# A change to a kernel

A Trainium2 kernel in raw Bass. Each change is traced through the code before it is run; then its result is given, and at the end why.

## The inputs

From the reference program:

~~~python
D_MODEL = 1024
BATCH = 1
SEQ = 1024
DEPTH = 1
CTX_LEN = 256
GRID_W = 64
N_MOD = 6
EPS = 1e-6
GLA_HEADS = 4
GLA_DK = 64
GLA_DV = 128
GLA_LR = 16
GLA_TAU = 16.0
GLA_CHUNK = 64
ML_HEADS = 4
ML_DH = 128
ML_CHUNK = 64
CONV_K = 3
N_GROUPS = 4
EXP_PER_GROUP = 8
N_EXPERTS = N_GROUPS * EXP_PER_GROUP
TOP_K = 2
D_EXPERT = 512
MOE_BLOCK = 128
GLA_QK_W = GLA_HEADS * GLA_DK
GLA_V_W = GLA_HEADS * GLA_DV
ML_W = ML_HEADS * ML_DH
MIX_W = GLA_V_W + ML_W
IN_SPLITS = (GLA_QK_W, GLA_QK_W, GLA_V_W, GLA_V_W, 2 * GLA_LR, 2 * ML_W, ML_W, ML_W, 2 * ML_HEADS, 2 * ML_HEADS)
IN_W = sum(IN_SPLITS)
MIX_WIDTH = 512
N_BRANCH = 4
MLA_HEADS = 8
QK_NOPE = 64
QK_ROPE = 32
V_HEAD = 64
Q_LORA = 384
KV_LORA = 256
ROPE_THETA = 10000.0
Q_BLOCK = 128
POOL_WINDOWS = (2, 4, 8, 16)
POOL_GROUP = MIX_WIDTH // 4
SSD_HEADS = 8
SSD_HEADDIM = 64
SSD_GROUPS = 2
SSD_STATE = 64
SSD_CHUNK = 128
CONV_WIDTH = 4
SSD_XBC = SSD_HEADS * SSD_HEADDIM + 2 * SSD_GROUPS * SSD_STATE
LRU_BLOCKS = 8
def setup_inputs(seed=0):
    out = dict(first_inputs(seed))
    for name, value in second_inputs(seed + 1).items():
        if name != "x":
            out[name + "_2"] = value
    return out
def setup_inputs(seed=0):
    import zlib
    import numpy as np
    out = dict(_drawn_inputs(seed))
    spreads = {}
    factors = {'ml_conv_b': 8.0,
     'ml_i_b': 8.0,
     'ml_norm_g': 3.014,
     'router_group_b': 3.49,
     'router_expert_b': 4.253,
     'q_norm_2': 8.0,
     'kv_norm_2': 8.0,
     'ssd_conv_b_2': 48.168,
     'ssd_d_2': 39.336,
     'lru_conv_b_2': 12.986,
     'lru_b_a_2': 200.0,
     'lru_b_i_2': 64.0,
     'g_ple_2': 200.0,
     'pool_scale_2': 5.961,
     'ssd_dt_bias_2': 64.0,
     'ssd_a_log_2': 8.0,
     'ssd_norm_2': 8.0,
     'lru_w_a_2': 2.925,
     'g_mlp_2': 3.628}
    for name, (base, spread) in spreads.items():
        noise = np.random.default_rng([zlib.crc32(name.encode()), seed]).standard_normal(out[name].shape)
        drawn = base * np.exp(spread * noise) if base else spread * noise
        out[name] = __import__('jax').numpy.asarray(drawn.astype(out[name].dtype))
    for name, factor in factors.items():
        out[name] = (out[name] * factor).astype(out[name].dtype)
    return out
~~~

## The kernel

This version passes the check below. Parts that the changes do not touch are left out, as marked.

~~~python
import math
from contextlib import ExitStack
import numpy as np
import concourse.bass as bass
from concourse import mybir
F32 = mybir.dt.float32
I32 = mybir.dt.int32
F32R = mybir.dt.float32r
U32 = mybir.dt.uint32
ALU = mybir.AluOpType
ACT = mybir.ActivationFunctionType
AX = mybir.AxisListType
P = 128
D = 1024
KD = D // P
SEQ, CTX = 1024, 256
# ... lines 17 to 19 left out
NCC, NCX = CTX // CH, SEQ // CH
NCH = NCC + NCX
GRID_W = 64
NEG = -1e30
BANK = 512
NE, NG, EG, DE = 32, 4, 8, 512
SLOT = 128
NBLK = SEQ * 2 // SLOT + NE
class Stage:
    def __init__(self, nc, name):
        self.nc, self.name, self.stack, self.used = nc, name, ExitStack(), []
# ... lines 31 to 39 left out
    def ps(self, name, shape=(P, BANK)):
        return self.stack.enter_context(self.nc.psum_tensor(f"{self.name}_{name}", list(shape), F32))
    def sem(self, name):
        self.used.append(self.nc.alloc_semaphore(f"{self.name}_{name}"))
        return self.used[-1]
    def sems(self, name, n):
        return [self.sem(f"{name}{i}") for i in range(n)]
class Steps:
    def __init__(self, eng, sem, n=0):
        self.eng, self.sem, self.n = eng, sem, n
    def then(self, ins):
        ins.then_inc(self.sem, 1)
        self.n = self.n + 1
        self.eng.wait_ge(self.sem, self.n)
def chunks_of(total, step=BANK):
    return [(a, min(step, total - a)) for a in range(0, total, step)]
def load(nc, name, pairs):
    with Stage(nc, name) as s:
        loaded = s.sem("loaded")
        with nc.Block() as block:
            @block.sync
            def _(sp):
                for dst, src in pairs:
                    sp.dma_start(dst, src).then_inc(loaded, 16)
                sp.wait_ge(loaded, 16 * len(pairs))
def product3(nc, out, w, x, first, last):
    nc.tensor.matmul(out, w[0], x[0], start=first, stop=False)
    nc.tensor.matmul(out, w[0], x[1], start=False, stop=False)
    return nc.tensor.matmul(out, w[1], x[0], start=False, stop=last)
# ... lines 69 to 74 left out
        self.low = [s.sb(f"low{j}", [P, size], F32R) for j in range(2)]
        self.w_in, self.rounded, self.split, self.used = s.sems("w_in", 2), s.sem("rounded"), s.sems("split", 2), s.sems("used", 2)
    def load(self, sp):
        with sp.Fori(0, self.turns // 2) as i:
            for j in range(2):
                sp.wait_ge(self.split[j], i)
                sp.dma_start(self.raw[j][:], self.w[i * 2 + j]).then_inc(self.w_in[j], 16)
# ... lines 82 to 92 left out
    def tile(self, j, k):
        return self.high[j][:, k * P:(k + 1) * P], self.low[j][:, k * P:(k + 1) * P]
GLA_H, GLA_DK, GLA_DV, LR = 4, 64, 128, 16
ML_H, ML_D = 4, 128
# ... lines 97 to 104 left out
        self.nc, self.A, self.C, self.h, self.mod = nc, A, C, (hh, hl), C["mod"]
        self.cs, self.bias = s.sb("cs", [P, KD, 2]), s.sb("bias", [P, 6 * KD])
# ... lines 107 to 111 left out
        self.pm, self.ps, self.slab = banks[0], banks[1:4], banks[4:8]
        self.x_in, self.w_in, self.low = s.sems("h_x_in", 3), s.sems("h_w_in", self.RING), s.sems("h_low", 2)
# ... lines 114 to 116 left out
        self.moved, self.turned = s.sem("h_moved"), s.sem("h_turned")
# ... lines 118 to 132 left out
        S = self.nc.scalar
# ... lines 134 to 172 left out
        V, st = self.nc.vector, Steps(dve, self.own)
# ... lines 174 to 221 left out
    def ready(self, pe, i):
        for x in range(2):
            pe.wait_ge(self.low[x], KD // 2 * (i + 1))
# ... lines 225 to 229 left out
        self.nc, self.A, self.R, self.h, self.banks = nc, A, R, (hh, hl), banks
# ... lines 231 to 233 left out
        self.raw, self.high, self.low = ([s.sb(f"{n}{j}", [P, D], dt) for j in range(2)] for n, dt in (("raw", F32), ("high", F32R), ("low", F32R)))
        self.one, self.ob = s.sb("one", [P, 1]), [s.sb(f"ob{j}", [P, BANK]) for j in range(3)]
        self.filled, self.begun, self.taken, self.rounded, self.turned, self.placed = (
            s.sem("z_" + n) for n in ("filled", "begun", "taken", "rounded", "turned", "placed"))
        self.w_in, self.split, self.used, self.stored = s.sems("w_in", 2), s.sems("split", 2), s.sems("used", 2), s.sems("z_stored", 3)
# ... lines 239 to 249 left out
    def load(self, sp, n):
        if n >= N_Z + 2:
            sp.wait_ge(self.modulated, 2 * (n - N_Z - 1))
        elif n >= 2:
            sp.wait_ge(self.split[n % 2], n // 2)
        sp.dma_start(self.raw[n % 2][:], self.A["w_in_s"][n] if n < N_Z else self.rest(n - N_Z)).then_inc(self.w_in[n % 2], 16)
# ... lines 256 to 317 left out
    def take(self, act, count, to=None):
        S = self.nc.scalar
# ... lines 320 to 362 left out
        self.nc, self.A, self.R, self.w, self.b = nc, A, R, w, b
# ... lines 364 to 366 left out
        self.consts, self.zeroed, self.summed, self.own, self.gated, self.stored = (
            s.sem("c_" + n) for n in ("consts", "zeroed", "summed", "own", "gated", "stored"))
        self.steps = 0
    def load(self, sp):
        for dst, src in ((self.w, "conv_w"), (self.b, "conv_b")):
            sp.dma_start(dst[:], self.A[src]).then_inc(self.consts, 16)
# ... lines 373 to 381 left out
        r0, r1 = (lo - CTX) // GRID_W, (a + m - CTX) // GRID_W
# ... lines 383 to 385 left out
        V, j, rows = self.nc.vector, n % 2, self.ROWS
        st = Steps(dve, self.own, self.steps)
# ... lines 388 to 408 left out
    def constants(s):
        return (s.sb("fac", [P, NCH, 2, 2, 3]), s.sb("up", [P, 2, P]), s.sb("upb", [P, 4]), s.sb("f", [P, 3, NCH]),
                s.sb("cv_w", [P, GridConv.TILES, 9]), s.sb("cv_b", [P, GridConv.TILES]))
    def __init__(self, nc, s, q, A, R, Z, pa, pk, pst, C, constants):
        self.nc, self.A, self.R, self.Z, self.pa, self.pk, self.pst, self.C = nc, A, R, Z, pa, pk, pst, C
# ... lines 414 to 436 left out
    def load(self, sp):
        for dst, src in ((self.up[:], self.A["gla_up_w"]), (self.upb[:], self.A["gla_up_b"])):
            sp.dma_start(dst, src).then_inc(self.got, 16)
        self.conv.load(sp)
# ... lines 441 to 445 left out
        V, st = self.nc.vector, Steps(dve, self.own)
# ... lines 447 to 486 left out
        S, u = self.nc.scalar, self.u
# ... lines 488 to 492 left out
        S, g, u, f = self.nc.scalar, self.g, self.u, self.f
# ... lines 494 to 547 left out
        V = self.nc.vector
        st = Steps(dve, self.own, self.done + 3 * n)
# ... lines 550 to 562 left out
        for half in range(2):
# ... lines 564 to 591 left out
class Memory:
    W = ML_D + 1
    def __init__(self, nc, s, q, A, R, Z, banks, C, earlier):
        self.nc, self.A, self.R, self.Z, self.C, self.earlier = nc, A, R, Z, C, earlier
        self.X, self.Q, self.EQ, self.EX = banks[0:4:2], banks[1:4:2], banks[4], banks[5]
        self.banks = [banks[0], banks[1], banks[4]]
# ... lines 598 to 609 left out
        (self.zeroed, self.got, self.exped, self.rows, self.turned, self.own, self.read, self.in_, self.start, self.o_done, self.den_read, self.stepped, self.updated) = (
            s.sem("m_" + n) for n in ("zeroed", "got", "exped", "rows", "turned", "own", "read", "in", "start", "o_done", "den_read", "stepped", "updated"))
        self.decayed, self.fourth, self.given = s.sem("m_decayed"), s.sem("m_fourth"), s.sem("m_given")
        self.rows_up, self.args, self.exps, self.qk_done, self.kt_done, self.q_in, self.weighed, self.kw_done, self.gave, self.arg_own, self.stored = (
            s.sems("m_" + n, 2) for n in ("rows_up", "args", "exps", "qk_done", "kt_done", "q_in", "weighed", "kw_done", "gave", "arg_own", "stored"))
# ... lines 615 to 625 left out
        V, st = self.nc.vector, Steps(dve, self.own)
        ig, fg, t, unit = self.ig, self.fg, self.t, self.unit
# ... lines 628 to 659 left out
        S = self.nc.scalar
# ... lines 661 to 666 left out
        S = self.nc.scalar
# ... lines 668 to 730 left out
        S, Z = self.nc.scalar, self.Z
# ... lines 732 to 748 left out
    def vector(self, dve):
        V, H, W = self.nc.vector, ML_H, self.W
# ... lines 751 to 754 left out
        scale = ML_D ** -0.5
# ... lines 756 to 759 left out
        st = Steps(dve, self.own, self.steps)
# ... lines 761 to 774 left out
                    st.then(V.tensor_tensor(self.arg[d][:], self.arg[d][:], self.C["cut"][:, d].unsqueeze(1).broadcast_to([P, H, CH]), ALU.min))
# ... lines 776 to 821 left out
def first_scans(nc, A, R, mod, C):
    with Stage(nc, "zs") as s:
# ... lines 824 to 827 left out
        constants = Linear.constants(s)
# ... lines 829 to 834 left out
        turned = [pst[:, 0], pst[:, 1]]
# ... lines 836 to 955 left out
class Bridge:
    H, NO, NW, NB, NT, NU = 8, 3, 3, 2, 3, 2 * KD
    def __init__(self, nc, A, R, C):
        self.nc, self.A, self.R, self.C, self.mod = nc, A, R, C, C["mod"]
# ... lines 960 to 969 left out
        self.raw_in, self.x_in = m.sems("raw_in", 3), m.sems("x_in", 2)
# ... lines 971 to 980 left out
        self.x1 = [s.sb(f"x1{j}", [P, BANK]) for j in range(self.NT)]
# ... lines 982 to 993 left out
        self.banks, self.lb, self.sm = [s.ps(f"b{j}") for j in range(self.NB)], s.ps("lb"), s.ps("sm")
# ... lines 995 to 1005 left out
    def half(self, c):
        return slice(c * BANK, (c + 1) * BANK)
    def sums_up_to(self, u):
        return (KD - 1) * (u // KD) + u % KD
    def load(self, sp):
        A, R = self.A, self.R
# ... lines 1012 to 1026 left out
        def residual(u):
            if u >= self.NT:
                sp.wait_ge(self.x1_out[u % self.NT], 16 * (u // self.NT))
                sp.wait_ge(self.x1_sq, u - self.NT + 1)
            sp.dma_start(self.x1[u % self.NT][:], A["xT"][:, u % KD, self.half(u // KD)]).then_inc(self.x1_in[u % self.NT], 16)
# ... lines 1032 to 1075 left out
    def gpsimd(self, pool):
        G = self.nc.gpsimd
        def gains(c):
# ... lines 1079 to 1081 left out
        def low(u):
            pool.wait_ge(self.w_high, u + 1)
            if u >= self.NW:
                pool.wait_ge(self.used, u - self.NW + 1)
            G.tensor_tensor(self.wl[u % self.NW][:], self.wraw[u % 2][:], self.wh[u % self.NW][:].bitcast(F32), ALU.subtract).then_inc(self.split, 1)
# ... lines 1087 to 1111 left out
    def tensor(self, pe):
        T, C, mod = self.nc.tensor, self.C, self.mod
        E = NG + NE
        def turn(c):
            pe.wait_ge(self.normed, c + 1)
            if c >= 2:
                pe.wait_ge(self.gated, c - 1)
            for n in range(KD):
                mm = T.transpose(self.pt[c % 2][:, n // 4, n % 4 * CH:(n % 4 + 1) * CH], self.y[c % 2][:, n * CH:(n + 1) * CH], C["ident"][:])
            mm.then_inc(self.turned, 1)
        def unit(u):
# ... lines 1123 to 1129 left out
            cut, j = self.half(u // KD), u % self.NW
# ... lines 1131 to 1134 left out
        def spread():
            pe.wait_ge(self.left, NCX)
            for k in range(KD):
                mm = T.matmul(self.pt[0][:, k // 4, k % 4 * P:(k % 4 + 1) * P], mod[:, 3 * KD + k, 0:1].broadcast_to([P, P]), C["ident"][:], start=True, stop=True)
            mm.then_inc(self.spread, 1)
# ... lines 1140 to 1223 left out
    def scalar(self, act):
        S = self.nc.scalar
        def square(c):
            act.wait_ge(self.added, c + 1)
            S.activation(self.out[c % self.NO][:, 1], self.out[c % self.NO][:, 0], ACT.Square).then_inc(self.squared, 1)
# ... lines 1229 to 1239 left out
        def round_(c):
            act.wait_ge(self.gated, c + 1)
            S.activation(self.mixh[:, :, c * CH:(c + 1) * CH], self.t[c % 2][:], ACT.Copy).then_inc(self.rounded, 1)
# ... lines 1243 to 1251 left out
        def squared(u):
# ... lines 1253 to 1351 left out
    def vector(self, dve):
        V, mod, H = self.nc.vector, self.mod, self.H
        st = Steps(dve, self.own)
# ... lines 1355 to 1363 left out
        def bias():
            dve.wait_ge(self.biased, 1)
            V.tensor_tensor(self.rb[:], self.banks[1][:, 0:NG + NE], self.rb[:], ALU.add).then_inc(self.bias_read, 1)
        def add(c):
            o = self.out[c % self.NO]
            dve.wait_ge(self.o_in[c], 32)
            V.tensor_tensor(o[:, 0], o[:, 0], o[:, 1], ALU.add).then_inc(self.added, 1)
# ... lines 1371 to 1389 left out
        def low(c):
            at = slice(c * CH, (c + 1) * CH)
            dve.wait_ge(self.rounded, c + 1)
            V.tensor_tensor(self.mixl[:, :, at], self.t[c % 2][:], self.mixh[:, :, at].bitcast(F32), ALU.subtract).then_inc(self.left, 1)
        def x1(u):
# ... lines 1395 to 1404 left out
        def mean(c):
            r = self.rc[:, 4 * c:4 * c + 4]
            dve.wait_ge(self.summed, c + 1)
            V.tensor_scalar(r, self.sm[:, 0:4], 1.0 / D, EPS, ALU.mult, ALU.add).then_inc(self.x_meant, 1)
            dve.wait_ge(self.x_rooted, c + 1)
            V.reciprocal(r, r).then_inc(self.x_inverted, 1)
# ... lines 1411 to 1457 left out
        def weigh(c):
            s, wt = slice(4 * c, 4 * c + 4), self.C["wt"]
            dve.wait_ge(self.soft, c + 1)
            st.then(V.tensor_reduce(self.gs[:, s], self.e5[:, s, 0:NG], AX.X, ALU.add))
            st.then(V.tensor_scalar(self.t8[:, s], self.e5[:, s, NG], 1.0, None, ALU.add))
            st.then(V.tensor_tensor(self.gs[:, s], self.gs[:, s], self.t8[:, s], ALU.mult))
            st.then(V.reciprocal(wt[:, s, 0], self.gs[:, s]))
            st.then(V.tensor_tensor(wt[:, s, 1], wt[:, s, 0], self.e5[:, s, NG], ALU.mult))
# ... lines 1466 to 1594 left out
def experts(nc, A, R, C, B):
    U = 4 * D
    with Stage(nc, "ex") as s:
        owner, pairs, raw_in, x_in = B.owner, B.pairs, B.raw_in, B.x_in
# ... lines 1599 to 1604 left out
        px, py, pg, pu, pt = s.ps("px", [P, 2 * BANK]), s.ps("py", [P, 2 * BANK]), s.ps("pg"), s.ps("pu"), s.ps("pt")
        carry = s.sb("carry", [P, 1])
        idx_in, scattered, stored = s.sem("idx_in"), s.sem("scattered"), s.sems("stored", 2)
        (carried, rounded, left, used, turned, xh_done, xl_done, silu, hid_done, h_turned, hh_done, hl_done, taken) = (s.sem(n) for n in (
            "carried", "rounded", "left", "used", "turned", "xh_done", "xl_done", "silu", "hid_done", "h_turned", "hh_done", "hl_done", "taken"))
        turn = lambda t: t.rearrange("p (k t) -> p k t", t=P)
        half = lambda t, x: t[:, x * 2 * D:(x + 1) * 2 * D]
        with nc.Block() as block:
# ... lines 1613 to 1615 left out
            def _(sp):
                def unit(m, slot, e, part):
                    if not isinstance(m, int) or m >= 3:
                        sp.wait_ge(left, m * 2 - 4)
                    sp.dma_start(raw[slot][:], A["expert_w"][e * 3 + part]).then_inc(raw_in[slot], 16)
# ... lines 1621 to 1657 left out
            def _(pe):
# ... lines 1659 to 1663 left out
                def up(u, out, start, j, halves=(0, 1)):
                    for x_ in halves:
                        pe.wait_ge(left, start + x_ + 1)
                        for k in range(4 * x_, 4 * x_ + 4):
                            cut = slice(k * DE, (k + 1) * DE)
# ... lines 1669 to 1679 left out
                with pe.Fori(0, n) as i:
                    for j in range(2):
# ... lines 1682 to 1692 left out
                        for x_ in range(2):
                            pe.wait_ge(left, b * 6 + (7 + x_))
                            for k in range(2 * x_, 2 * x_ + 2):
                                for g in range(2):
                                    cut = slice(k * D + g * BANK, k * D + (g + 1) * BANK)
# ... lines 1698 to 1750 left out
            def _(dve):
                V = nc.vector
                def low(u, slot, order, x_):
                    dve.wait_ge(rounded, order + 1)
                    V.tensor_tensor(half(wl[u], x_), half(raw[slot], x_), half(wh[u], x_).bitcast(F32), ALU.subtract).then_inc(left, 1)
# ... lines 1756 to 1764 left out
                with dve.Fori(0, n) as i:
                    for j in range(2):
# ... lines 1767 to 1774 left out
                        V.tensor_tensor(hl[:], turn(pt[:]), hh[:].bitcast(F32), ALU.subtract).then_inc(hl_done, 1)
# ... lines 1776 to 1779 left out
def first_block(nc, A, R, C):
    with Stage(nc, "b1") as s:
        mod = C["mod"]
        C["blanked"], C["cleared"] = s.sem("blanked"), s.sem("cleared")
        first_scans(nc, A, R, mod, C)
        with Stage(nc, "moe") as m:
            B = Bridge(nc, A, R, C)
# ... lines 1787 to 1790 left out
            with Stage(nc, "br") as s:
                B.room(s)
                with nc.Block() as block:
                    @block.sync
                    def _(sp):
                        B.load(sp)
# ... lines 1797 to 1809 left out
MH, NOPE, ROPE, VH = 8, 64, 32, 64
# ... lines 1811 to 1822 left out
class Join:
    NR = 3
    def __init__(self, nc, s, q, A, R, C, high, rest, gains, banks):
        self.nc, self.A, self.R, self.C, self.h, self.gains = nc, A, R, C, (high, rest), gains
        self.dest, self.wt, self.mod = C["dest"], C["wt"], C["mod"]
        self.x = q.sb("x", [P, KD, SEQ])
        self.r = [[q.sb(f"r{j}{k}", [P, D]) for k in range(2)] for j in range(self.NR)]
        self.y, self.sq = ([q.sb(f"{n}{j}", [P, D]) for j in range(2)] for n in ("y", "sq"))
        self.hy = [q.sb(f"hy{j}", [P, BANK]) for j in range(4)]
        self.gf, self.gg, self.w2 = q.sb("gf", [P, KD]), q.sb("gg", [P, KD]), q.sb("w2", [P, KD, 2])
# ... lines 1833 to 1851 stand in the diff
            sp.dma_start(self.R["xa"][k], self.x[:, k, :]).then_inc(self.stored, 16)
        self.over(sp)
    def over(self, eng):
        eng.wait_ge(self.stored, 16 * KD)
    def gather(self, pool, t):
        if t >= self.NR:
            pool.wait_ge(self.mixed, t - self.NR + 1)
        for k in range(2):
            self.nc.gpsimd.indirect_dma_start(out=self.r[t % self.NR][k][:], out_offset=None, in_=self.R["yrows"],
                                              in_offset=bass.IndirectOffsetOnAxis(ap=self.dest[:, t, k:k + 1], axis=0)).then_inc(self.got[t % self.NR], 16)
    def cut(self, c):
# ... lines 1863 to 1894 stand in the diff
                V.scalar_tensor_tensor(xs, self.pt[t % 2][k // 4][:, k % 4 * P:(k % 4 + 1) * P], self.mod[:, 5 * KD + k, 0:1], xs, ALU.mult, ALU.add).then_inc(self.added, 1)
        def mean(c):
            v, v2, ts = self.v[:, 4 * c:4 * c + 4], self.v2[:, 4 * c:4 * c + 4], self.ps[:, 8 * c:8 * c + 8].rearrange("p (t s) -> p t s", s=2)
            dve.wait_ge(self.summed, 4 * c + 4)
            V.tensor_scalar(v2, ts, 1.0 / D, None, ALU.mult).then_inc(self.meant, 1)
            dve.wait_ge(self.meant, 3 * c + 1)
            V.tensor_scalar(v[:, :, 0], v2[:, :, 0], EPS, None, ALU.add).then_inc(self.meant, 1)
            dve.wait_ge(self.meant, 3 * c + 2)
            V.scalar_tensor_tensor(v[:, :, 1], v[:, :, 0], EPS, v2[:, :, 1], ALU.mult, ALU.add).then_inc(self.meant, 1)
            dve.wait_ge(self.rooted, c + 1)
            V.reciprocal(v2, v).then_inc(self.inverted, 1)
        def scale(c, k):
# ... lines 1907 to 1934 stand in the diff
                x = self.x[:, k, self.cut(c)]
                ins = V.scalar_tensor_tensor(x, x, self.gf[:, k:k + 1], self.pf[c][:], ALU.mult, ALU.mult)
# ... lines 1937 to 1942 stand in the diff
                act.wait_ge(self.summed, t - 1)
            S.activation(self.sq[t % 2][:].rearrange("p (k t) -> p k t", t=P), self.x[:, :, t * P:(t + 1) * P], ACT.Square).then_inc(self.squared, 1)
        def root(c):
            act.wait_ge(self.meant, 3 * c + 3)
            S.activation(self.v[:, 4 * c:4 * c + 4], self.v[:, 4 * c:4 * c + 4], ACT.Sqrt).then_inc(self.rooted, 1)
# ... lines 1948 to 1967 stand in the diff
            if t >= 2:
                pe.wait_ge(self.added, KD * (t - 1))
            for k in range(KD):
                mm = T.transpose(self.pt[t % 2][k // 4][:, k % 4 * P:(k % 4 + 1) * P], self.y[t % 2][:, k * P:(k + 1) * P], C["ident"][:])
            mm.then_inc(self.turned, 1)
        def sums(t):
# ... lines 1974 to 1979 stand in the diff
        def spread(out, c, x):
            for t in range(4 * c, 4 * c + 4):
# ... lines 1982 to 2002 stand in the diff
        self.W = Weights(nc, s, A["w_ug"], D, N_UG)
        self.ob = [s.sb(f"ob{j}", [P, SEQ]) for j in range(2)]
        self.begun, self.taken, self.stored = s.sem("begun"), s.sem("u_taken"), s.sems("u_stored", 2)
        self.made = self.moved = 0
    def load(self, sp, n):
        if n < N_UG:
            if n >= 2:
                sp.wait_ge(self.W.split[n % 2], n // 2)
            sp.dma_start(self.W.raw[n % 2][:], self.W.w[n]).then_inc(self.W.w_in[n % 2], 16)
    def fill(self, pool):
        self.nc.gpsimd.memset(self.W.one[:], 1.0).then_inc(self.W.filled, 1)
    def halve(self, pool, n):
        W, g, j = self.W, self.nc.gpsimd, n % 2
        pool.wait_ge(W.filled, 1)
        pool.wait_ge(W.w_in[j], 16 * (n // 2 + 1))
        if n >= 2:
            pool.wait_ge(W.used[j], n // 2)
# ... lines 2020 to 2039 stand in the diff
            n, c = divmod(m, 2)
            if c:
                act.wait_ge(self.W.used[n % 2], n // 2 + 1)
            else:
                act.wait_ge(self.begun, n + 1)
# ... lines 2045 to 2054 left out
class Rope:
    def __init__(self, nc, s, A):
        self.nc, self.A = nc, A
        self.cos, self.sin, self.swap = s.sb("cos", [P, SEQ]), s.sb("sin", [P, SEQ]), s.sb("swap", [P, P])
        self.got, self.angled, self.own, self.done = s.sem("r_got"), s.sem("r_angled"), s.sem("r_own"), s.sem("r_done")
    def room(self, q):
        self.pos, self.inv = q.sb("pos", [P, SEQ], I32), q.sb("inv", [P, 1])
    def load(self, sp):
        sp.dma_start(self.pos[:], self.A["positions"].broadcast_to([P, SEQ])).then_inc(self.got, 16)
        sp.dma_start(self.inv[:], self.A["rope_inv"]).then_inc(self.got, 16)
        sp.dma_start(self.swap[:], self.A["swap"]).then_inc(self.got, 16)
    def vector(self, dve):
        V, st, cosf, sinf = self.nc.vector, Steps(dve, self.own), self.cos, self.sin
        dve.wait_ge(self.got, 48)
# ... lines 2069 to 2072 left out
        st.then(V.tensor_scalar(cosf[:], cosf[:], ROUND, None, ALU.subtract))
# ... lines 2074 to 2088 left out
class Recurrence:
    HALVES = 4
    def __init__(self, nc, s, q, A, R, F, banks):
        self.nc, self.A, self.R, self.F, self.ps = nc, A, R, F, banks
# ... lines 2093 to 2095 left out
        self.xc, self.r, self.it = ([q.sb(f"{n}{j}", [P, SEQ]) for j in range(2)] for n in ("xc", "r", "it"))
        self.wa, self.wi, self.cw = q.sb("wa", [P, 4, P]), q.sb("wi", [P, 4, P]), q.sb("cw", [P, 4, 4])
        self.cb, self.ba, self.bi, self.lam, self.sp8 = (q.sb(n, [P, 4]) for n in ("cb", "ba", "bi", "lam", "sp8"))
        (self.got, self.convd, self.summed, self.gated, self.ready, self.own, self.stored, self.done, self.act_own, self.gelued) = (
            s.sem("l_" + n) for n in ("got", "convd", "summed", "gated", "ready", "own", "stored", "done", "act_own", "gelued"))
        self.x_in, self.g_in = s.sem("l_x_in"), s.sem("l_g_in")
    def constants(self, sp):
        for p_, q_ in ((self.wa, "lru_w_a"), (self.wi, "lru_w_i"), (self.cw, "lru_conv_w"), (self.cb, "lru_conv_b"), (self.ba, "lru_b_a"),
                       (self.bi, "lru_b_i"), (self.lam, "lru_lambda")):
            sp.dma_start(p_[:], self.A[q_]).then_inc(self.got, 16)
    def load(self, sp, n):
        if n < 8:
            self.F.landed(sp, n)
            if n % 2:
                sp.wait_ge(self.g_in, 16 * (n // 2))
                sp.dma_start(self.g[n // 2][:], self.R["u"][n]).then_inc(self.g_in, 16)
            else:
                sp.wait_ge(self.x_in, 16 * (n // 2))
                sp.dma_start(self.x[n // 2][:, 3:], self.R["u"][n]).then_inc(self.x_in, 16)
    def vector(self, dve):
        V, st = self.nc.vector, Steps(dve, self.own)
# ... lines 2117 to 2146 left out
    def tensor(self, pe):
        self.F.multiply(pe, 4)
        for n in range(4):
            pe.wait_ge(self.convd, n + 1)
            if n:
                pe.wait_ge(self.gated, 4 * n)
            for c in range(4):
                w = self.wa if c < 2 else self.wi
                self.nc.tensor.matmul(self.ps[c][:], w[:, n, :], self.xc[n % 2][:, c % 2 * BANK:(c % 2 + 1) * BANK], start=True, stop=True).then_inc(self.summed, 1)
            self.F.multiply(pe, self.HALVES)
    def scalar(self, act):
        S, a, t, sp8 = self.nc.scalar, self.a, self.t, self.sp8
# ... lines 2159 to 2188 left out
class Pooling:
    def __init__(self, nc, s, q, A, R, F, banks, buf):
        self.nc, self.A, self.R, self.F, self.ps, self.buf = nc, A, R, F, banks, buf
# ... lines 2192 to 2194 left out
        self.got, self.u_in, self.pooled, self.summed, self.own, self.moved = (
            s.sem("p_" + n) for n in ("got", "u_in", "pooled", "summed", "own", "moved"))
        self.stored = s.sems("p_stored", 2)
    def constants(self, sp):
        for a, b in ((self.inv[:], self.A["pool_inv"].rearrange("(o g) t -> o g t", o=1).broadcast_to([P, 4, PAD])),
                     (self.w[:], self.A["w_pool"]), (self.sc[:], self.A["pool_scale"])):
            sp.dma_start(a, b).then_inc(self.got, 16)
    def load(self, sp, n):
        if U_POOL <= n < U_POOL + 4:
            self.F.landed(sp, n)
            sp.wait_ge(self.u_in, 16 * (n - U_POOL))
            sp.dma_start(self.u[:, n - U_POOL, PAD:], self.R["u"][n]).then_inc(self.u_in, 16)
# ... lines 2207 to 2222 left out
    def tensor(self, pe):
        self.F.multiply(pe, 4)
        for g in range(4):
            pe.wait_ge(self.pooled, g + 1)
            if g >= 2:
                pe.wait_ge(self.moved, 2 * (g - 1))
            for c in range(2):
                self.nc.tensor.matmul(self.ps[2 * (g % 2) + c][:], self.w[:, g, :], self.d[g % 2][:, c * BANK:(c + 1) * BANK], start=True, stop=True).then_inc(self.summed, 1)
            self.F.multiply(pe, 1)
# ... lines 2232 to 2244 left out
class StateSpace:
# ... lines 2246 to 2264 left out
    def load(self, sp, n):
# ... lines 2266 to 2345 left out
    def tensor(self, pe):
        mm_, ps, C = self.nc.tensor.matmul, self.ps, self.C
        turn = self.nc.tensor.transpose
# ... lines 2349 to 2465 left out
class Attention:
# ... lines 2467 to 2487 left out
    def tensor(self, pe):
        mm_, ps, C, turn, F = self.nc.tensor.matmul, self.ps, self.C, self.nc.tensor.transpose, self.F
# ... lines 2490 to 2523 left out
        def ready(h):
            pe.wait_ge(self.rotated, h + 2)
            pe.wait_ge(self.k_done, 2 * h + 2)
# ... lines 2527 to 2578 left out
    def scalar(self, act):
# ... lines 2580 to 2611 left out
        def weigh(n):
            w = (n % self.QB + 1) * P
            act.wait_ge(self.maxed, n + 1)
            for x, (a, m) in enumerate(chunks_of(w)):
                ins = S.activation(self.pr[n % 2][:, a:a + m], ps[x][:, 0:m], ACT.Exp, bias=self.mx[n % 2][:, 1:2], scale=self.SCALE,
                                   accum_out=self.sm[n % 2][:, x:x + 1])
            ins.then_inc(self.exped, 1)
# ... lines 2619 to 2650 left out
    def vector(self, dve):
# ... lines 2652 to 2693 left out
        for n in range(MH * self.QB):
            h, b = divmod(n, self.QB)
# ... lines 2696 to 2714 left out
def mixers(nc, A, R, C, h, gains):
    with Stage(nc, "m") as s:
        banks = [s.ps(f"b{j}") for j in range(8)]
        F, rope = Projection(nc, s, A, R, h, banks[5:8]), Rope(nc, s, A)
        with Stage(nc, "jn") as q:
            F.join = join = Join(nc, s, q, A, R, C, *h, gains, banks)
# ... lines 2721 to 2723 left out
            with Stage(nc, "po") as q2:
                pool = Pooling(nc, s, q2, A, R, F, banks, lru.room[0:2])
        with Stage(nc, "sd") as q:
            ssd = StateSpace(nc, s, q, A, R, F, banks, C, (lru, pool))
        with Stage(nc, "at") as q:
            att = Attention(nc, s, q, A, R, F, banks, C, rope, (ssd,))
# ... lines 2730 to 2738 stand in the diff
                join.store(sp)
                sp.wait_ge(rope.done, 2)
                lru.constants(sp)
                for n in range(N_UG):
                    if n >= 2:
                        F.load(sp, n + 2)
                    F.store(sp, n)
                    lru.load(sp, n)
                    if n == U_POOL - 1:
                        pool.constants(sp)
                    pool.load(sp, n)
                    ssd.load(sp, n)
# ... lines 2751 to 2753 left out
            @block.gpsimd
            def _(pool_):
                F.fill(pool_)
                join.gpsimd(pool_, lambda n: F.halve(pool_, n))
                for n in range(2, N_UG):
# ... lines 2759 to 2765 stand in the diff
                att.tensor(pe)
                F.multiply(pe, N_UG * 2)
            @block.scalar
            def _(act):
                join.scalar(act)
# ... lines 2771 to 2777 left out
            def _(dve):
                join.vector(dve)
                rope.vector(dve)
                join.over(dve)
# ... lines 2782 to 2786 left out
def merge(nc, A, R, high, rest):
    with Stage(nc, "me") as s:
        turns = 4 * KD // 2
        W = Weights(nc, s, A["w_branch"], D, turns)
# ... lines 2791 to 2795 left out
        y_in, y_high, y_low, g_in, gated, summed, weighed, added, rounded, left = (
            s.sem("y_in"), s.sem("y_high"), s.sem("y_low"), s.sems("g_in", 4), *(s.sem(n) for n in ("gated", "summed", "weighed", "added", "acc_rounded", "left")))
        total = 4 * KD
        with nc.Block() as block:
# ... lines 2800 to 2802 left out
            def _(sp):
                sp.dma_start(yr[:], y_of(BRANCHES[0])).then_inc(y_in, 16)
                for n in range(total):
                    if n % 2 == 0:
                        i = n // 2
                        if i >= 2:
                            sp.wait_ge(W.split[i % 2], i // 2)
                        sp.dma_start(W.raw[i % 2][:], W.w[i]).then_inc(W.w_in[i % 2], 16)
                    if n >= 4:
                        sp.wait_ge(weighed, n - 3)
                    sp.dma_start(g[n % 4][:], R["gates"][BRANCHES[n // KD] * KD + n % KD]).then_inc(g_in[n % 4], 16)
# ... lines 2814 to 2817 left out
            def _(pool):
                W.halve(pool)
            @block.tensor
            def _(pe):
                for n in range(total):
                    b, i = n // KD, n // 2
                    pe.wait_ge(W.split[i % 2], i // 2 + 1)
                    if n >= 4:
                        pe.wait_ge(weighed, n - 3)
                    for c in range(2):
                        cut = slice(c * BANK, (c + 1) * BANK)
# ... lines 2829 to 2857 left out
                def low(b):
                    for k in range(4):
                        dve.wait_ge(y_high, 4 * b + k + 1)
                        V.tensor_tensor(yl[b % 2][:, k], yr[:, k], yh[b % 2][:, k].bitcast(F32), ALU.subtract).then_inc(y_low, 1)
# ... lines 2862 to 2888 left out
def second_block(nc, A, R, C, out):
    tiles_of = lambda r: r.rearrange("k p t -> p k t")
    with Stage(nc, "b2") as s:
        gains = s.sb("gains", [P, 4, KD])
# ... lines 2893 to 2896 left out
class Tail:
    NB, NW, NHID = 6, 3, KD + 1
# ... lines 2899 to 2955 left out
    def load(self, sp):
        half = lambda c: slice(c * BANK, (c + 1) * BANK)
# ... lines 2958 to 2973 left out
    def low(self, pool):
        for u in range(len(self.units)):
            m = self.width(u)
            pool.wait_ge(self.rounded, u + 1)
            if u >= self.NW:
                pool.wait_ge(self.used, u - self.NW + 1)
            self.nc.gpsimd.tensor_tensor(self.wl[u % self.NW][:, 0:m], self.raw[u % 2][:, 0:m], self.wh[u % self.NW][:, 0:m].bitcast(F32), ALU.subtract).then_inc(self.split, 1)
    def tensor(self, pe):
        for u, (kind, c, q, n) in enumerate(self.units):
            cut = slice(c * BANK, (c + 1) * BANK)
# ... lines 2984 to 3022 left out
    def scalar(self, act):
# ... lines 3024 to 3036 left out
        for u, (kind, c, q, n) in enumerate(self.units):
            b, cut = self.banks[u % self.NB], slice(c * BANK, (c + 1) * BANK)
# ... lines 3039 to 3068 left out
    def vector(self, dve):
        V = self.nc.vector
        for i, part in enumerate(self.p):
            cut = slice(i % 2 * BANK, (i % 2 + 1) * BANK)
# ... lines 3073 to 3079 left out
        def mean(j):
            dve.wait_ge(self.sums, j + 1)
            if j:
                dve.wait_ge(self.scaled, min(j, 4) * KD)
            if j == 5:
                dve.wait_ge(self.final, KD)
            V.tensor_scalar(self.rs[:], self.pn[:], 1.0 / D, EPS, ALU.mult, ALU.add).then_inc(self.meant, 1)
            dve.wait_ge(self.rooted, j + 1)
            V.reciprocal(self.rs[:], self.rs[:]).then_inc(self.inverted, 1)
        def scale(j, k):
# ... lines 3090 to 3103 left out
        def remainder(j, k):
            cut = slice(j % 2 * BANK, (j % 2 + 1) * BANK)
# ... lines 3106 to 3162 left out
SCRATCH = dict(z_small=(64, TOT), z_g=(KD, P, SEQ), mqk=(8, P, TOT), og=(2, SEQ, 512), om=(2, SEQ, 512),
               x1=(KD, P, SEQ), h2rows=(SEQ, D), yrows=(NBLK * SLOT, D),
# ... lines 3165 to 3233 left out
def lay_out_second(I, A):
# ... lines 3235 to 3247 left out
    half = ROPE // 2
# ... lines 3249 to 3292 left out
~~~

## The check

Each version is built for the chip and then run in the instruction-level simulator with its race detector on. The run must end, and the outputs must be finite and agree with the reference within bounds. A version can fail by a data race, a semaphore race, a deadlock, NaN or inf, wrong values, a read of memory that it has not written, or a refusal by the build. The simulator fills memory that was never written with NaN and refuses most reads of bytes that still belong to an earlier tile. The race detector takes semaphore waits and drains, with what follows from them, as order. Queue order serves between TensorE's matmuls and transposes, except in the row-tile case below; on another engine it does not order a compute instruction's write after an earlier compute instruction's read, whatever the distance. It also counts as data races, when nothing orders them, two engines on one PSUM bank and 32-partition quadrant, reads included; two matmuls from different row tiles of one tiling mode into one bank and quadrant; and two Pool instructions in which different Q7 cores both read or both write the same 16 partitions, the cores being counted from each operand's start partition. A wait on an engine's compute instruction covers its earlier compute instructions. Most reads of SBUF or PSUM bytes last written under another tensor's name are refused, padding included.

## Change 1, to the kernel above

~~~diff
--- before.py
+++ after.py
@@ -1833,19 +1833,24 @@
         self.v, self.v2 = q.sb("v", [P, NCX, 2]), q.sb("v2", [P, NCX, 2])
         self.pt = [banks[0:2], banks[2:4]]
         self.ps, self.pr, self.pf = banks[4], banks[5:7], banks[0:2]
-        self.got, self.x_in = s.sems("j_got", self.NR), s.sems("j_x_in", 2)
-        (self.g_in, self.own, self.mixed, self.turned, self.added, self.squared, self.summed, self.meant, self.rooted, self.inverted, self.spread, self.scaled,
+        self.got, self.x_in = s.sems("j_got", self.NR), s.sems("j_x_in", 4)
+        (self.g_in, self.own, self.weighed, self.mixed, self.turned, self.added, self.squared, self.summed, self.meant, self.rooted, self.inverted, self.spread, self.scaled,
          self.h_high, self.ended, self.stored) = (s.sem("j_" + n) for n in (
-             "g_in", "own", "mixed", "turned", "added", "squared", "summed", "meant", "rooted", "inverted", "spread", "scaled", "h_high", "ended", "stored"))
-        self.h_low = s.sems("j_h_low", 2)
+             "g_in", "own", "weighed", "mixed", "turned", "added", "squared", "summed", "meant", "rooted", "inverted", "spread", "scaled", "h_high", "ended", "stored"))
+        self.low_even, self.low_odd = s.sem("j_low_even"), s.sem("j_low_odd")
     def load(self, sp):
-        for c in range(2):
-            cut = slice(c * BANK, (c + 1) * BANK)
-            sp.dma_start(self.x[:, :, cut], self.R["x1"].rearrange("k p t -> p k t")[:, :, cut]).then_inc(self.x_in[c], 16)
-            if c == 0:
-                sp.dma_start(self.gf[:], self.A["final_g"]).then_inc(self.g_in, 16)
-                for n, g in enumerate(("g_mix", "g_mlp", "g_ple", "g_final")):
-                    sp.dma_start(self.gains[:, n, :], self.A[g]).then_inc(self.g_in, 16)
+        sp.dma_start(self.gf[:], self.A["final_g"]).then_inc(self.g_in, 16)
+        sp.dma_start(self.gains[:, 0, :], self.A["g_mix"]).then_inc(self.g_in, 16)
+        self.residual(sp, 0)
+        self.residual(sp, 1)
+    def residual(self, sp, q):
+        cut = slice(q * 2 * P, (q + 1) * 2 * P)
+        sp.dma_start(self.x[:, :, cut], self.R["x1"].rearrange("k p t -> p k t")[:, :, cut]).then_inc(self.x_in[q], 16)
+    def load_rest(self, sp):
+        self.residual(sp, 2)
+        self.residual(sp, 3)
+        for n, g in enumerate(("g_mlp", "g_ple", "g_final")):
+            sp.dma_start(self.gains[:, 1 + n, :], self.A[g]).then_inc(self.g_in, 16)
     def store(self, sp):
         for k in range(KD):
             sp.wait_ge(self.ended, k + 1)
@@ -1863,32 +1868,33 @@
         return slice(c * BANK, (c + 1) * BANK)
     def low(self, ns, eng, c, k):
         eng.wait_ge(self.h_high, c * KD + k + 1)
-        ns.tensor_tensor(self.h[1][:, k, self.cut(c)], self.hy[k % 4][:], self.h[0][:, k, self.cut(c)].bitcast(F32), ALU.subtract).then_inc(self.h_low[c], 1)
+        ns.tensor_tensor(self.h[1][:, k, self.cut(c)], self.hy[k % 4][:], self.h[0][:, k, self.cut(c)].bitcast(F32), ALU.subtract).then_inc(
+            self.low_odd if k % 2 else self.low_even, 1)
     def gpsimd(self, pool, halve):
         for t in range(NCX):
             self.gather(pool, t)
-            if t == self.NR - 1:
+            if t == 4:
                 halve(0)
+            if t == 6:
                 halve(1)
-        for k in range(KD):
-            self.low(self.nc.gpsimd, pool, 0, k)
+        for c in range(2):
+            for k in range(1, KD, 2):
+                self.low(self.nc.gpsimd, pool, c, k)
     def vector(self, dve):
         V, st = self.nc.vector, Steps(dve, self.own)
         at = lambda t: slice(t * P, (t + 1) * P)
-        dve.wait_ge(self.g_in, 80)
-        st.then(V.tensor_tensor(self.gg[:], self.gf[:], self.gains[:, 0, :], ALU.mult))
-        st.then(V.memset(self.w2[:], 1.0))
-        st.then(V.tensor_tensor(self.w2[:, :, 1], self.gf[:], self.gf[:], ALU.mult))
+        def constants():
+            dve.wait_ge(self.g_in, 32)
+            st.then(V.tensor_tensor(self.gg[:], self.gf[:], self.gains[:, 0, :], ALU.mult))
+            st.then(V.memset(self.w2[:], 1.0))
+            st.then(V.tensor_tensor(self.w2[:, :, 1], self.gf[:], self.gf[:], ALU.mult))
         def mix(t):
-            r0, r1 = self.r[t % self.NR]
             dve.wait_ge(self.got[t % self.NR], 32 * (t // self.NR + 1))
-            if t >= 2:
-                dve.wait_ge(self.turned, t - 1)
-            st.then(V.tensor_scalar(self.y[t % 2][:], r0[:], self.wt[:, t, 0:1], None, ALU.mult))
-            V.scalar_tensor_tensor(self.y[t % 2][:], r1[:], self.wt[:, t, 1:2], self.y[t % 2][:], ALU.mult, ALU.add).then_inc(self.mixed, 1)
+            dve.wait_ge(self.weighed, t + 1)
+            V.scalar_tensor_tensor(self.y[t % 2][:], self.r[t % self.NR][1][:], self.wt[:, t, 1:2], self.y[t % 2][:], ALU.mult, ALU.add).then_inc(self.mixed, 1)
         def add(t):
-            if t % 4 == 0:
-                dve.wait_ge(self.x_in[t // 4], 16)
+            if t % 2 == 0:
+                dve.wait_ge(self.x_in[t // 2], 16)
             dve.wait_ge(self.turned, t + 1)
             for k in range(KD):
                 xs = self.x[:, k, at(t)]
@@ -1907,28 +1913,38 @@
             if c == 0 and k == 0:
                 dve.wait_ge(self.added, KD * 4)
             if c or k >= 4:
-                dve.wait_ge(self.h_low[c if k >= 4 else 0], k - 3 if k >= 4 else KD)
+                dve.wait_ge(self.low_odd if k % 2 else self.low_even, 4 * c + k // 2 - 1 if k >= 4 else k // 2 + 3)
             dve.wait_ge(self.spread, 4 * c + 4)
             V.scalar_tensor_tensor(self.hy[k % 4][:], self.x[:, k, self.cut(c)], self.gg[:, k:k + 1], self.pr[c][:], ALU.mult, ALU.mult).then_inc(self.scaled, 1)
+        def half(c):
+            for k in range(KD + 1):
+                if k < KD:
+                    scale(c, k)
+                if k % 2:
+                    self.low(V, dve, c, k - 1)
         mix(0)
+        constants()
         mix(1)
         add(0)
-        for t in range(2, NCX):
-            mix(t)
-            add(t - 1)
-            if t == 5:
-                mean(0)
-            if t >= 6:
-                for k in range(4 * (t - 6), 4 * (t - 6) + 4):
-                    scale(0, k)
-        add(NCX - 1)
+        mix(2)
+        add(1)
+        mix(3)
+        add(2)
+        add(3)
+        mix(4)
+        mean(0)
+        mix(5)
+        half(0)
+        add(4)
+        mix(6)
+        add(5)
+        mix(7)
+        add(6)
+        add(7)
         mean(1)
-        for k in range(KD + 1):
-            if k < KD:
-                scale(1, k)
-            if k:
-                self.low(V, dve, 1, k - 1)
-        dve.wait_ge(self.h_low[1], KD)
+        half(1)
+        dve.wait_ge(self.low_even, KD)
+        dve.wait_ge(self.low_odd, KD)
         dve.wait_ge(self.spread, 16)
         for k in range(KD):
             for c in range(2):
@@ -1937,6 +1953,11 @@
             ins.then_inc(self.ended, 1)
     def scalar(self, act):
         S = self.nc.scalar
+        def weigh(t):
+            act.wait_ge(self.got[t % self.NR], 32 * (t // self.NR + 1))
+            if t >= 2:
+                act.wait_ge(self.turned, t - 1)
+            S.activation(self.y[t % 2][:], self.r[t % self.NR][0][:], ACT.Identity, bias=0.0, scale=self.wt[:, t, 0:1]).then_inc(self.weighed, 1)
         def square(t):
             act.wait_ge(self.added, KD * (t + 1))
             if t >= 2:
@@ -1948,20 +1969,25 @@
         def round_(c, k):
             act.wait_ge(self.scaled, c * KD + k + 1)
             S.activation(self.h[0][:, k, self.cut(c)], self.hy[k % 4][:], ACT.Copy).then_inc(self.h_high, 1)
-        for t in range(5):
+        weigh(0)
+        weigh(1)
+        for t in range(3):
+            weigh(t + 2)
             square(t)
+        square(3)
+        weigh(5)
         root(0)
-        square(5)
-        for k in range(4):
+        for k in range(KD):
             round_(0, k)
-        square(6)
-        for k in range(4, KD):
-            round_(0, k)
-        square(7)
+        weigh(6)
+        square(4)
+        weigh(7)
+        for t in range(5, NCX):
+            square(t)
         root(1)
         for k in range(KD):
             round_(1, k)
-    def tensor(self, pe):
+    def tensor(self, pe, unit):
         T, C = self.nc.tensor, self.C
         def turn(t):
             pe.wait_ge(self.mixed, t + 1)
@@ -1974,6 +2000,8 @@
             pe.wait_ge(self.squared, t + 1)
             if t == 4:
                 pe.wait_ge(self.meant, 1)
+            if t == 0:
+                pe.wait_ge(self.own, 3)
             for k in range(KD):
                 mm = T.matmul(self.ps[:, 2 * t:2 * t + 2], self.sq[t % 2][:, k * P:(k + 1) * P], self.w2[:, k, :], start=k == 0, stop=k == KD - 1)
             mm.then_inc(self.summed, 1)
@@ -1982,21 +2010,30 @@
                 T.matmul(out[:, t % 4 * P:(t % 4 + 1) * P], self.v2[:, t, x:x + 1].broadcast_to([P, P]), C["ident"][:], start=True, stop=True).then_inc(self.spread, 1)
         turn(0)
         turn(1)
-        sums(0)
-        for t in range(2, NCX):
+        for t in range(2, 4):
+            sums(t - 2)
             turn(t)
-            if t == 6:
-                pe.wait_ge(self.inverted, 1)
-                spread(self.pr[0], 0, 1)
-            sums(t - 1)
-        sums(NCX - 1)
+        sums(2)
+        sums(3)
+        turn(4)
+        pe.wait_ge(self.inverted, 1)
+        spread(self.pr[0], 0, 1)
+        turn(5)
+        unit(0)
+        turn(6)
+        turn(7)
+        sums(4)
+        sums(5)
+        unit(2)
+        sums(6)
+        sums(7)
         pe.wait_ge(self.inverted, 2)
         spread(self.pr[1], 1, 1)
         pe.wait_ge(self.added, KD * NCX)
         for c in range(2):
             spread(self.pf[c], c, 0)
-    def ready(self, pe, c):
-        pe.wait_ge(self.h_low[c], KD)
+    def ready(self, pe, c, k):
+        pe.wait_ge(self.low_odd if k % 2 else self.low_even, 4 * c + k // 2 + 1)
 class Projection:
     def __init__(self, nc, s, A, R, h, banks):
         self.nc, self.R, self.h, self.total, self.banks = nc, R, h, 2 * N_UG, banks
@@ -2020,20 +2057,24 @@
         g.tensor_tensor(W.high[j][:], W.raw[j][:], W.one[:].broadcast_to([P, D]), ALU.mult).then_inc(W.rounded, 1)
         pool.wait_ge(W.rounded, n + 1)
         g.tensor_tensor(W.low[j][:], W.raw[j][:], W.high[j][:].bitcast(F32), ALU.subtract).then_inc(W.split[j], 1)
+    AHEAD = (0, 2)
+    def unit(self, pe, m):
+        n, c = divmod(m, 2)
+        cut = slice(c * BANK, (c + 1) * BANK)
+        if c == 0:
+            pe.wait_ge(self.W.split[n % 2], n // 2 + 1)
+        if m >= len(self.banks):
+            pe.wait_ge(self.taken, m - len(self.banks) + 1)
+        for k in range(KD):
+            if n == 0:
+                self.join.ready(pe, c, k)
+            mm = product3(self.nc, self.banks[m % len(self.banks)][:], self.W.tile(n % 2, k), (self.h[0][:, k, cut], self.h[1][:, k, cut]),
+                          k == 0, k == KD - 1)
+        mm.then_inc(self.W.used[n % 2] if c else self.begun, 1)
     def multiply(self, pe, count=1):
         for m in range(self.made, min(self.made + count, self.total)):
-            n, c = divmod(m, 2)
-            cut = slice(c * BANK, (c + 1) * BANK)
-            if n == 0:
-                self.join.ready(pe, c)
-            if c == 0:
-                pe.wait_ge(self.W.split[n % 2], n // 2 + 1)
-            if m >= len(self.banks):
-                pe.wait_ge(self.taken, m - len(self.banks) + 1)
-            for k in range(KD):
-                mm = product3(self.nc, self.banks[m % len(self.banks)][:], self.W.tile(n % 2, k), (self.h[0][:, k, cut], self.h[1][:, k, cut]),
-                              k == 0, k == KD - 1)
-            mm.then_inc(self.W.used[n % 2] if c else self.begun, 1)
+            if m not in self.AHEAD:
+                self.unit(pe, m)
             self.made += 1
     def take(self, act, count=1):
         for m in range(self.moved, min(self.moved + count, self.total)):
@@ -2730,9 +2771,10 @@
         with nc.Block() as block:
             @block.sync
             def _(sp):
+                join.load(sp)
                 F.load(sp, 0)
-                join.load(sp)
                 F.load(sp, 1)
+                join.load_rest(sp)
                 rope.load(sp)
                 F.load(sp, 2)
                 F.load(sp, 3)
@@ -2759,7 +2801,7 @@
                     F.halve(pool_, n)
             @block.tensor
             def _(pe):
-                join.tensor(pe)
+                join.tensor(pe, lambda m: F.unit(pe, m))
                 lru.tensor(pe)
                 pool.tensor(pe)
                 ssd.tensor(pe)
~~~

### Trace

1. The diff, hunk by hunk.
 - Join's constructor: `x_in` grows from 2 to 4 semaphores, `weighed` is new, and `h_low` becomes `low_even` and `low_odd`.
 - `load`: two gains DMAs on `g_in`, then residual quarters 0 and 1. `load_rest`: quarters 2 and 3, then three more gains DMAs on `g_in`.
 - `low` and `gpsimd`: Pool takes odd k of both halves; the halves of the weights move to t = 4 and t = 6.
 - `vector`: `constants()` waits `g_in` at 32; the first multiply of `mix` leaves; `add` waits per quarter; `scale` waits on the parity semaphores; the order is new.
 - `scalar`: `weigh` is new, and the order changes.
 - `tensor`: an `own` wait, a new order, and `unit(0)` and `unit(2)` ahead of time.
 - `ready` is now per k. Projection gains `unit` and `AHEAD`.
 - SP order becomes `join.load`, `F.load(0)`, `F.load(1)`, `join.load_rest`.

2. Residual quarters. `residual(sp, q)` loads columns 256q to 256q+255 under `x_in[q]`. `add(t)` waits `x_in[t // 2]` at t = 0, 2, 4, 6, and tile t uses columns 128t to 128t+127. Tiles 0 and 1 lie in quarter 0; tiles 6 and 7 lie in quarter 3. Each semaphore has one DMA and the value 16. This closes.

3. Gains. Is `dve.wait_ge(self.g_in, 32)` tied to `final_g` and `g_mix`? `load` issues those two, each with `then_inc(self.g_in, 16)`. SP then issues two quarters and two weight loads (n = 0 and 1, with no wait in `F.load`, because its wait has `if n >= 2`). `load_rest` then issues `g_mlp`, `g_ple` and `g_final`, again with `then_inc(self.g_in, 16)`. No printed wait on SP stands between the pairs. Five DMAs, 80 in total, can therefore be in flight on one semaphore while DVE waits for 32. DVE reaches that wait only after `mix(0)`, which needs gathers and `weigh(0)`, so the later three may well be issued by then.

4. Could issue order save the threshold? The Trainium skill's DMA page says that completion is not FIFO per issuing engine, and that two in-flight DMAs sharing a semaphore let the later one's early engine completions fill the count. Thus 32 can be made up in part of increments from, say, `g_mlp`, with `gf` not fully landed. The old wait was for 80, the whole sum, where only one set of increments meets it. The new one can be met by different increments. In the same kernel `lru.load` waits `g_in` for 16*(n//2) before each further DMA, which removes exactly this ambiguity; nothing like that is present here. This is a semaphore race, and `gf` and `gains[:, 0]` are read on its strength.

5. `weigh`. ACT reads `r[t%3][0]` after `got`, waits `turned` at t-1 for the reuse of `y[t%2]`, and increments `weighed`. `mix(t)` waits `weighed` at t+1 and so updates y after ACT. For the reuse of r: gather(t) waits `mixed` at t-2, and that mix followed the weigh, so both reads are covered. The immediate bias and the [P,1] scale are in the form ACTIVATE takes. This closes.

6. Does the new order deadlock?
 - ACT: weigh 0, 1, 2, square 0, weigh 3, square 1, weigh 4, square 2, square 3, weigh 5, root 0. weigh(2) needs turned 1, square(0) needs added 8, weigh(3) turned 2, and weigh(4) turned 3.
 - PE: turn 0, 1, sums 0, turn 2, sums 1, turn 3, sums 2, 3, turn 4. turn(2) needs mixed 3 and added 8; DVE gives mix(2) after add(0). turn(4) needs mixed 5 and added 24; DVE has add(3), then mix(4), before `mean(0)`.
 - mean(0) needs summed 4, which needs squared 4 and added 32; all precede it.
 - Pool: gather(7) needs mixed 5, met before `half(0)`. Pool then reaches its odd lows, as `scale(0,4)` and later ones need.
 - Late part: after turn(5) and unit(0), turn(6) needs mixed 7 and added 40, given by mix(6) and add(4) after half(0). weigh(6) needs turned 5 and weigh(7) turned 6, both available.
 No cycle is found.

7. hy reuse. `scale(c,k)` for k = 4 waits low_even 4c+1, for k = 7 low_odd 4c+2. For c = 1, k = 0 waits low_even 3 and k = 3 waits low_odd 4. Slot k%4 was last read by k-4 of that parity; for c = 1, k = 0 that is c = 0, k = 4, the third even low. Each semaphore has one incrementing engine. This closes.

8. PSUM under `unit(0)`. Which bank does it write? `Projection(..., banks[5:8])` makes m = 0 use `banks[5]`. Join has `self.pr = banks[5:7]`, so `pr[0]` is `banks[5]` as well. DVE's `scale(0, k)` reads `self.pr[0]` for k = 0 to 7. `unit(0)` waits `split[0]` at 1, then `ready(pe, 0, 0)`, which is low_even 1, and starts the matmul with start=True into that bank. low_even 1 comes from `low(V, dve, 0, 0)`, issued after `scale(0,1)` and before `scale(0,2)`. Scales 2 to 7 are still to read the bank, and nothing holds PE back from it. The old `ready` waited for all eight lows of the half and had covered this. This is a data race and a bank conflict. `unit(2)` uses `banks[7]`, which Join does not use, and reads half 0 of h after per-k waits for n = 0 done in unit(0); it closes.

9. Bookkeeping of AHEAD. `multiply` skips m = 0 and 2 but counts them. `begun` still increments for 0 then 2, and unit(1) follows with used[0], while ACT waits in m order. unit(1) writes `banks[6]` = `pr[1]` and waits low_even 5 at first, but it comes after spread 16 and not after all scales by a printed wait. However, the last spreads wait `v2` and `added` only, so PE can reach unit(1) while `scale(1,k)` still reads `pr[1]`. It is the same kind of overlap as step 8.

10. Weighing. Two kinds of fault stand: the ambiguous 32 on `g_in` (steps 3 and 4), and PE's writes over `pr[0]` and `pr[1]` under DVE's reads (steps 8 and 9). Both are independent of values. The `g_in` wait is met near the very start, before any square or mean, while the bank conflict needs `half(0)` much later. The forecast is a semaphore race first, with the data race as the near alternative.

Verdict before the run: it fails with a semaphore race (chance of passing: 3 in 100).

### Result

The version failed with a semaphore race.

~~~text
SemaphoreRace: DVE (I-15100) waits for semaphore $124 m_j_g_in >= 32, which can be met by SP (I-8346) (incremented it to 16), SP (I-8347) (incremented it to 32) and also by SP (I-8355) (incremented it to 64), SP (I-8356) (incremented it to 80): on hardware the wait may pass after either.
~~~

## Trying a fix

Steps 3 and 4 found it: DVE I-15100 is the wait for 32, SP I-8346 and I-8347 the counted pair, I-8355 and I-8356 `load_rest` DMAs. Those need their own semaphore and wait. Steps 8 and 9 found the bank overlap, mended too.

~~~diff
--- before.py
+++ after.py
@@ -1833,6 +1833,7 @@
         self.v, self.v2 = q.sb("v", [P, NCX, 2]), q.sb("v2", [P, NCX, 2])
         self.pt = [banks[0:2], banks[2:4]]
-        self.ps, self.pr, self.pf = banks[4], banks[5:7], banks[0:2]
+        self.ps, self.pr, self.pf = banks[4], [banks[7], banks[2]], banks[0:2]
         self.got, self.x_in = s.sems("j_got", self.NR), s.sems("j_x_in", 4)
+        self.g_rest = s.sem("j_g_rest")
         (self.g_in, self.own, self.weighed, self.mixed, self.turned, self.added, self.squared, self.summed, self.meant, self.rooted, self.inverted, self.spread, self.scaled,
          self.h_high, self.ended, self.stored) = (s.sem("j_" + n) for n in (
@@ -1851,5 +1852,5 @@
         self.residual(sp, 3)
         for n, g in enumerate(("g_mlp", "g_ple", "g_final")):
-            sp.dma_start(self.gains[:, 1 + n, :], self.A[g]).then_inc(self.g_in, 16)
+            sp.dma_start(self.gains[:, 1 + n, :], self.A[g]).then_inc(self.g_rest, 16)
     def store(self, sp):
         for k in range(KD):
@@ -1859,4 +1860,5 @@
     def over(self, eng):
         eng.wait_ge(self.stored, 16 * KD)
+        eng.wait_ge(self.g_rest, 48)
     def gather(self, pool, t):
         if t >= self.NR:
~~~

`g_in` now totals 32 and `g_rest` 48, each awaited whole. `unit(0)` no longer shares `pr[0]`: `unit(2)` enters `banks[7]` after `sums(4)`, hence after `half(0)` and `add(4)`. `pr[1]` takes `banks[2]` after `inverted` 2, hence after `add(7)`; lru's matmul there waits for `convd`, likely raised by DVE after Join. One more semaphore and a hidden use of these banks remain as risks, both small. Chance of passing: 85 in 100.

The patched version passed the check.

The patched version passed the check; it was not run on a chip. The pass confirms that 32 on `g_in` now counts only two DMAs. The patch cures that fault and keeps the early `unit(0)` and `unit(2)` and the waits per k. The run does not test the bank hunk alone, and the try's view of lru's use of `banks[2]` rests partly on left-out lines. `over` makes both SP and DVE wait for `g_rest`.

## Why change 1 failed

The rule that decides is the one behind the checker's message: an increment that a wait does not count, and that could otherwise help to meet it, must be ordered after the wait or after the increments that the wait counts. The `load_rest` DMAs on `g_in` are ordered after neither. The Trainium skill's DMA page gives the chip's side: a later DMA's engine completions can fill the count, and stale partitions have been seen from such sharing. So `gg` and `w2` could be computed from a `gf` that has not fully landed. Before the change, `dve.wait_ge(self.g_in, 80)` asked for the full sum.

The trace in hindsight. Steps 3 and 4 decided it. One detail of step 6 is false: `scale(0,4)` does not need Pool's odd lows, since it waits for `low_even` at 1, which DVE increments; the first scale that needs one is `scale(0,5)`, with `low_odd` at 1. The finding of no cycle does not depend on it. The bank overlaps of steps 8 and 9 follow from the code, but no run shows them: the first ended in the semaphore race, and the patched version has neither. Whether the check would have reported them was not run.

To carry over. When a wait asks for only a part of what several DMAs add to one semaphore, check whether the increments of the remaining DMAs are ordered after the wait or after the increments that it counts. If they are ordered after neither, they can help to meet it.
